# A change to a kernel

A Trainium2 kernel in Tile. Each change is traced through the code before it is run; then its result is given, and at the end why.

## The inputs

From the reference program:

~~~python
D_MODEL = 1024
BATCH = 1
SEQ = 1024
DEPTH = 2
DEC_BATCH = 1
DEC_SEQ = 64
PAST_LEN = 512
CHUNK = 64
N_AB = (DEPTH + 1) // 2
N_CD = DEPTH // 2
EPS = 1e-6
NEG_INF = -1e30
H_A = 4
DK_A = 128
DV_A = 128
ROPE_BASE = 10000.0
H_B = 4
DH_B = 64
DV_B = 2 * DH_B
T5_BUCKETS = 32
T5_MAX_DIST = 128
Q_BLOCK = 128
H_C = 8
DH_C = 64
BAND_CHUNKS = 8
C_WINDOW = BAND_CHUNKS * CHUNK
REL_CLIP = 128
H_D = 8
P_D = 64
D_INNER = H_D * P_D
G_D = 2
N_D = 128
CONV_D = 4
CONV_DIM_D = D_INNER + 2 * G_D * N_D
D_FF = 2816
CONV_F = 3
AB_SPLITS = (H_A * DK_A, H_A * DK_A, H_A * DV_A, H_A * DV_A, H_B * 2 * DH_B, H_B * 2 * DH_B, H_B * DV_B)
D_IN_AB = sum(AB_SPLITS)
D_OUT_AB = H_A * DV_A + H_B * DV_B
CD_SPLITS = (H_C * DH_C, H_C * DH_C, H_C * DH_C, D_INNER, CONV_DIM_D, H_D)
D_IN_CD = sum(CD_SPLITS)
D_OUT_CD = H_C * DH_C + D_INNER
kernel_name = 'streaming_hybrid_retention_diffattn_band_ssd'
~~~

The reference program's inputs, by name, type and shape:

~~~text
x_prompt: float32 [1, 1024, 1024]
x_sample: float32 [1, 64, 1024]
cache_ret_state: float32 [1, 1, 4, 128, 128]
cache_b_k: float32 [1, 1, 512, 4, 128]
cache_b_v: float32 [1, 1, 512, 4, 128]
cache_c_k: float32 [1, 1, 512, 8, 64]
cache_c_v: float32 [1, 1, 512, 8, 64]
state_d_conv: float32 [1, 1, 3, 1024]
state_d_ssm: float32 [1, 1, 8, 64, 128]
state_ffn_conv: float32 [2, 1, 2, 2816]
c_prompt: float32 [1, 1024]
c_sample: float32 [1, 1024]
w_mod: float32 [2, 1024, 6144]
b_mod: float32 [2, 6144]
norm_g: float32 [2, 2, 1024]
final_g: float32 [1024]
t5_table: float32 [32, 4]
w_in_ab: float32 [1, 1024, 3584]
w_out_ab: float32 [1, 1024, 1024]
ret_gn: float32 [1, 512]
lam_q: float32 [1, 2, 64]
lam_k: float32 [1, 2, 64]
diff_gn: float32 [1, 128]
w_in_cd: float32 [1, 1024, 3080]
w_out_cd: float32 [1, 1024, 1024]
rel_table: float32 [1, 257, 8]
d_conv_w: float32 [1, 4, 1024]
d_conv_b: float32 [1, 1024]
d_dt_bias: float32 [1, 8]
d_a_log: float32 [1, 8]
d_skip: float32 [1, 8]
d_norm_g: float32 [1, 512]
w_up: float32 [2, 1024, 5632]
ffn_conv_w: float32 [2, 3, 2816]
ffn_conv_b: float32 [2, 2816]
w_down: float32 [2, 2816, 1024]
~~~

## The kernel

This version passes the check below. Parts that the changes do not touch are left out, as marked.

~~~python
import math
from contextlib import ExitStack
import numpy as np
import concourse.bass as bass
import concourse.tile as tile
from concourse import mybir
F32 = mybir.dt.float32
F32R = mybir.dt.float32r
AF = mybir.ActivationFunctionType
ALU = mybir.AluOpType
AX = mybir.AxisListType
PSUM = bass.MemoryType.PSUM
DRAM = bass.MemoryType.DRAM
P = 128
D = 1024
KT = 8
SEQ = 1024
DEC = 64
DFF = 2816
NF = DFF // P
NPAIR = NF // 2
# ... lines 22 to 34 left out
WU = 2112
NWA = 10
TOK = 1088
HALF = 544
SM = 480
DN = [384, 384, 320]
PIECES = [[(0, 0, 384, 2, 0)], [(0, 384, 544, 2, 0), (1, 0, 224, 162, 0)], [(1, 224, 480, 2, 0), (1, 480, 544, 260, 1)]]
NST = 6
NFM = [12, 9]
# ... lines 44 to 51 stand in the diff
NLO = 2
NG = 4
LA = [4, 1]
# ... lines 55 to 64 left out
VL = 6
CLD = 1
NW = 8
# ... lines 68 to 71 left out
BW = [1.478, 2.848, 2.025, 3.0]
# ... lines 73 to 77 left out
def const_arrays():
    c = np.zeros((P, C_END), np.float64)
    i = np.arange(P)
    c[:, C_ID:C_ID + P] = np.eye(P)
    c[:, C_J:C_J + P] = np.eye(P)[::-1]
# ... lines 83 to 90 left out
    half = 64
# ... lines 92 to 108 left out
class PsPools:
    def __init__(self, tc, stack, spec, shared):
        self.t = {tag: (stack.enter_context(tc.tile_pool(name=f"ps_{tag}", bufs=b, space=PSUM, reuse_waits="tile")), shape) for tag, b, shape in spec}
# ... lines 112 to 115 left out
    def tile(self, tag, name):
        if tag == "g":
            turn = self.turns[self.n % len(self.turns)]
            self.n += 1
            if turn:
                return self.shared.tile([P, 512], F32, tag="gs", name=name)
        if tag not in self.t:
            return self.shared.tile([P, 512], F32, tag="gs", name=name)
        p, shape = self.t[tag]
        return p.tile(shape, F32, tag=tag, name=name)
def build(ctx, tc, A, O, stop=None):
    nc = tc.nc
    V, S, G, T = nc.vector, nc.scalar, nc.gpsimd, nc.tensor
    SY = nc.sync
    def pool(name, bufs=1, space=None, stack=ctx):
        kw = {} if space is None else {"space": space}
        return stack.enter_context(tc.tile_pool(name=name, bufs=bufs, reuse_waits="tile", **kw))
    cp = pool("cp")
    wrp = pool("wrp", 2)
# ... lines 135 to 138 left out
    def stt(out, in0, scalar, in1, op0, op1, **kw):
        V.scalar_tensor_tensor(out=out, in0=in0, scalar=scalar, in1=in1, op0=op0, op1=op1, **kw)
    def dram1(name, rows, cols):
        return dp.tile([rows, cols], F32, name=name, tag=name)
# ... lines 143 to 150 left out
    gmod = [cp.tile([P, KT, 2], F32, name=f"gmod{i}") for i in range(4)]
    nlam = cp.tile([P, 1], F32, name="nlam")
    fo = [cp.tile([P, 2, 2, NF], F32, name=f"fo{l}") for l in range(2)]
    SY.dma_start(out=ident, in_=A["cst"][:, C_ID:C_ID + P])
# ... lines 155 to 157 left out
    def w_src(w, c0, n):
        return w[:, c0:c0 + n].rearrange("(k p) n -> p k n", p=P)
    def load_raw(src, k, n, parts=1):
        raw = wrp.tile([P, WU], F32, tag="raw", name="raw")
        v = raw[:, :k * n].rearrange("p (k n) -> p k n", n=n)
        SY.dma_start(out=v, in_=src)
        return raw
    def split_w(raw, sz, urgent=False):
        hi = wsp.tile([P, WU], F32R, tag="whi", name="whi")
        lo = wsp.tile([P, WU], F32R, tag="wlo", name="wlo")
        n = 2 if urgent else 1
        for i in range(n):
            eng = V if urgent and i == 0 else G
            sl = slice(sz * i // n, sz * (i + 1) // n)
            S.copy(hi[:, sl], raw[:, sl])
            eng.tensor_tensor(out=lo[:, sl], in0=raw[:, sl], in1=hi[:, sl].bitcast(F32), op=ALU.subtract)
        return hi, lo
    def load_cols(w, c0, n=256, urgent=False):
        hi, lo = split_w(load_raw(w_src(w, c0, n), KT, n), KT * n, urgent)
        return [t[:, :KT * n].rearrange("p (k n) -> p k n", n=n) for t in (hi, lo)]
    def load_rows(w, r0):
        src = w[r0:r0 + 256, :].rearrange("(k p) n -> p k n", p=P)
        hi, lo = split_w(load_raw(src, 2, D), 2 * D)
        return [t[:, :2 * D].rearrange("p (k n) -> p k n", n=D) for t in (hi, lo)]
    def gemm_fm(ps, w, mo, a, n, ks=KT, first=True, last=True, b=2):
# ... lines 183 to 190 left out
    def fm_parts(ps, w, mo, a, n, b=2):
        whi, wlo = w
        ahi, alo = a
        mms = []
# ... lines 195 to 197 left out
        for i, (lt, rh) in enumerate(mms):
# ... lines 199 to 218 left out
    def act_tile(i, c, name=None):
        return hp.tile([P, KT, CA[c]], F32R, tag=f"h{i}{c}", name=name or f"h{i}{c}")
# ... lines 221 to 223 left out
            pair = [act_tile(i, c) for i in ("hi", "lo")]
# ... lines 225 to 252 left out
    def rstd_bcast(accs, c, dg, pp, tag="t", starts=None):
        ps = pp.tile("t", "nps")
# ... lines 255 to 259 left out
        V.tensor_scalar(out=r3, in0=ps[:, 0:3], scalar1=1.0 / D, scalar2=EPS, op0=ALU.mult, op1=ALU.add)
        G.tensor_tensor(out=r3, in0=r3, in1=mhalf[:, 0:3], op=ALU.pow)
        dv = dg[:, 0:3 * P].rearrange("p (j n) -> p j n", n=P)
        V.tensor_tensor(out=dv, in0=ident.unsqueeze(1).to_broadcast([P, 3, P]), in1=r3.unsqueeze(2).to_broadcast([P, 3, P]), op=ALU.mult)
        yield
        psb = pp.tile(tag, "nbc")
        T.matmul(out=psb[:, :3 * P], lhsT=ones, rhs=dg[:, :3 * P], start=True, stop=True)
# ... lines 267 to 273 left out
        hi, lo = a[c]
# ... lines 275 to 285 left out
        for _ in norm_steps(*args):
# ... lines 287 to 295 left out
    def load_params(st, pp, which):
# ... lines 297 to 311 left out
        for i in which:
            parts = spec[i]
# ... lines 314 to 323 left out
    fcw = [pT[1 + l][:, 0:66].rearrange("p (t f) -> p t f", f=NF) for l in range(2)]
    fcb = [pT[1 + l][:, 66:88] for l in range(2)]
# ... lines 326 to 357 left out
        V.tensor_reduce(out=m4, in_=ps.rearrange("p (j n) -> p j n", n=P), axis=AX.X, op=ALU.add)
        mod_bias(l, u, m4)
    def mod_steps(l, units, pp, stage):
        fin = None
        for u in units:
            src = mod_src(l, u)
            acc = None
            for j0 in range(0, KT, 2):
                rv = stage()[:, :512].rearrange("p (j n) -> p j n", n=256)
                SY.dma_start(out=rv, in_=src[:, j0:j0 + 2, :])
                yield
                if fin:
                    fin()
                    fin = None
                if acc is None:
                    acc = sm.tile([P, 2, 256], F32, tag="macc", name="macc", bufs=1)
                for s in range(2):
                    for j in range(j0, j0 + 2):
                        if j == 0:
                            V.tensor_scalar_mul(acc[:, s, :], rv[:, 0, :], cact[:, 0, s:s + 1])
                        else:
                            stt(acc[:, s, :], rv[:, j - j0, :], cact[:, j, s:s + 1], acc[:, s, :], ALU.mult, ALU.add)
            def fin(u=u, acc=acc):
                mod_sum(l, u, pp.tile("t", "mps"), [acc[:, s, :] for s in range(2)])
        yield
        fin()
    def mod_scale(l, i):
        sc = modT[l][:, 24 * i + 8:24 * i + 16, :]
        gb = normg[:, 2 * l + i, :].unsqueeze(2).to_broadcast([P, KT, 2])
        stt(gmod[2 * l + i], sc, 1.0, gb, ALU.add, ALU.mult)
    def sh_of(l, i):
        return modT[l][:, 24 * i:24 * i + 8, :]
    def gate_of(l, i):
        return modT[l][:, 24 * i + 16:24 * i + 24, :]
    xs_d = dram1("xspill", P, KT * XW).rearrange("p (k n) -> p k n", k=KT)
    def x_spill(x, c):
        SY.dma_start(out=xs_d[:, :, XO[c]:XO[c] + CN[c]], in_=x[c][:, :, :CN[c]])
# ... lines 395 to 400 left out
    def out_proj(w, a, gate, pp, resid, after, wts):
        def unit(u, c):
            for m in range(2):
                ps = pp.tile("g", "ops")
                gemm_fm(ps, wts[u], P * m, a[c], CN[c])
                resid(c, 2 * u + m, ps, gate)
        for u in range(2):
            unit(u, 2)
        for u in (2, 3):
            wts.append(load_cols(w, 256 * u))
        for c in range(3):
            unit(2, c)
            unit(3, c)
            after(c)
    yd = [[dram1(f"yd{l}{i}", NF * P, TOK).rearrange("(f p) n -> p f n", p=P) for i in range(2)] for l in range(2)]
# ... lines 416 to 422 stand in the diff
            for c in (2, 0, 1):
                for k in range(KT):
# ... lines 425 to 429 left out
                    SY.dma_start(out=xs_d[:, k, XO[c] + p0:XO[c] + p0 + hi - lo], in_=self.x[k][t][:, lo:hi])
        def resid(self, c, m, ps, gate):
# ... lines 432 to 438 stand in the diff
                acc = w("nacc")
                for k in ks:
                    sq = acc if k == ks[0] else w("nsq")
                    q = 0
                    for (t, lo, hi, p0, s) in PIECES[c]:
                        S.activation(out=sq[:, q:q + hi - lo], in_=self.x[k][t][:, lo:hi], func=AF.Square)
                        q += hi - lo
# ... lines 446 to 451 stand in the diff
                    next(gen)
            except StopIteration as e:
                rs = e.value
            self.spill(c)
            for k in range(KT):
                q = 0
                for (t, lo, hi, p0, s) in PIECES[c]:
                    v = self.x[k][t][:, lo:hi]
                    r0 = q if q + hi - lo <= 2 * P or n == 3 * P else 3 * P - (hi - lo)
                    stt(v, v, gm[:, k, s:s + 1], rs[:, r0:r0 + hi - lo], ALU.mult, ALU.mult)
                    S.activation(out=v, in_=v, func=AF.Identity, bias=sh[:, k, s:s + 1])
                    q += hi - lo
        def tags(self, c):
            ts = [act_tile(i, c, "bt").rearrange("p k n -> p (k n)") for i in ("hi", "lo")]
            return [t[:, HALF * i:HALF * (i + 1)] for i in range(5) for t in ts]
        def first_terms(self):
            self.ops = {1: [], 2: []}
# ... lines 469 to 486 stand in the diff
                V.tensor_tensor(out=t4, in0=x21, in1=t2, op=ALU.subtract)
# ... lines 488 to 497 stand in the diff
    def up_raw(l, f):
        raw = wrp.tile([P, WU], F32, tag="raw", name="raw")
# ... lines 500 to 573 stand in the diff
            for i in (1, 2):
                for b, e in ((0, SM), (SM + i, HALF)):
                    stt(e2f[:, b:e], s1f[:, 2 + b - i:2 + e - i], cw[2 - i], e2f[:, b:e], ALU.mult, ALU.add)
# ... lines 577 to 583 stand in the diff
                V.tensor_mul(ef, ef, uf)
                split(u[:, :HALF], e[:, :HALF], ef, G if t else V)
# ... lines 586 to 606 stand in the diff
                for m in range(KT):
                    ps = pp.tile("g", "dps")
                    mms = []
                    for (yhi, ylo), (whi, wlo) in parts:
                        for k in range(2):
                            wh, wl = whi[:, k, P * m:P * m + P], wlo[:, k, P * m:P * m + P]
                            mms += [(wh, yhi[:, k, cs]), (wh, ylo[:, k, cs]), (wl, yhi[:, k, cs])]
                    for i, (lt, rh) in enumerate(mms):
                        T.matmul(out=ps[:, :n], lhsT=lt, rhs=rh, start=(i == 0), stop=(i == len(mms) - 1))
                    for (b, e, s) in SEG[c]:
                        o = b - (4 if s else 2)
                        stt(x[c][:, m, b:e], ps[:, o:o + e - b], gate[:, m, s:s + 1], x[c][:, m, b:e], ALU.mult, ALU.add)
                    side.step()
                if js[-1] == NPAIR - 1:
                    after(c)
    def ffn_state(l, pp):
        ps = pp.tile("t", "fops")
        T.transpose(ps[:4 * NF, :P], fo[l].rearrange("p s t f -> p (s t f)"), ident)
        ft = sm.tile([P, P], F32, tag="ft", name="ft", bufs=1)
        S.copy(ft[:4 * NF, :], ps[:4 * NF, :P])
# ... lines 627 to 630 left out
    tn5 = dram1("tn5", P, 4 * 256)
    tnr = dram1("tnr", P, 8 * 256)
    def build_bias(pp, wk, kt):
        jr = kt()[:, :P]
        SY.dma_start(out=jr, in_=A["cst"][:, C_J:C_J + P])
        SY.dma_start(out=far5, in_=A["t5_table"][15].partition_broadcast(P))
        SY.dma_start(out=farr, in_=A["rel_table"][0, 256].partition_broadcast(P))
# ... lines 638 to 641 left out
        SY.dma_start(out=tab5, in_=A["t5_table"])
        G.memset(tab[:, 20:28], 0.0)
        SY.dma_start(out=tabr[:, 0:2, :], in_=A["rel_table"][0, 0:256, :].rearrange("(k p) h -> p k h", p=P))
        SY.dma_start(out=tabr[0:1, 2, :], in_=A["rel_table"][0, 256:257, :])
# ... lines 646 to 673 left out
    pgl = ctx.enter_context(tc.tile_pool(name="pgl", bufs=2, space=PSUM, reuse_waits="tile"))
# ... lines 675 to 678 left out
    pm = PsPools(tc, sta, [("s", 2, [P, 1024]), ("t", 2, [P, 512])], pgl)
# ... lines 680 to 685 left out
    def kt_(name="kt"):
        return mp.tile([P, 512], F32, tag="kt", name=name, bufs=NKT)
    def t9(tile_):
        return tile_[:, :9 * P].rearrange("p (t n) -> p t n", n=P)
    def load_two_raw(w, c0, c1):
        raw = wrp.tile([P, WU], F32, tag="raw", name="raw")
        v = raw[:, :2048].rearrange("p (k s n) -> p k s n", s=2, n=P)
        SY.dma_start(out=v[:, :, 0, :], in_=w_src(w, c0, P))
        SY.dma_start(out=v[:, :, 1, :], in_=w_src(w, c1, P))
# ... lines 695 to 697 left out
    def split_two(raw, urgent=False):
        hi, lo = split_w(raw, 2048, urgent)
# ... lines 700 to 707 left out
        for _ in main:
# ... lines 709 to 725 left out
    SY.dma_start(out=craw[:, 0, :], in_=A["c_prompt"].rearrange("o (p j) -> (o p) j", j=KT))
    SY.dma_start(out=craw[:, 1, :], in_=A["c_sample"].rearrange("o (p j) -> (o p) j", j=KT))
    cth = sm.tile([P, 2, KT], F32, tag="cth", name="cth", bufs=1)
    S.activation(out=cth, in_=craw, func=AF.Tanh, scale=0.5)
# ... lines 730 to 739 left out
    def early(i, c):
        t = hp.tile([P, KT, CA[c]], F32, tag=f"h{i}{c}", name=f"st{i}{c}").rearrange("p k n -> p (k n)")
        return [t[:, 1024 * j:1024 * (j + 1)] for j in range(3)]
    def mod_halves(u, halves):
        src = mod_src(0, u)
        out = []
        for i, h in enumerate(halves):
            hv = h.rearrange("p (j n) -> p j n", n=256)
# ... lines 748 to 771 left out
        ps = pm.tile("g", "mps")
        for j in range(KT):
            T.matmul(out=ps[:2, :256], lhsT=cact[:, j, :], rhs=hv[j // 4][:, j % 4, :], start=(j == 0), stop=(j == KT - 1))
        row = kt_("mrow")[:, :256]
# ... lines 776 to 802 left out
        V.tensor_scalar(out=r3, in0=r3, scalar1=1.0 / D, scalar2=EPS, op0=ALU.mult, op1=ALU.add)
        G.tensor_tensor(out=r3, in0=r3, in1=mhalf[:, 0:3], op=ALU.pow)
        dg = kt_("dg")
        V.tensor_tensor(out=dg[:, :384].rearrange("p (j n) -> p j n", n=P), in0=ident.unsqueeze(1).to_broadcast([P, 3, P]), in1=r3.unsqueeze(2).to_broadcast([P, 3, P]), op=ALU.mult)
        ps = pm.tile("t", "nbc")
        T.matmul(out=ps[:, :384], lhsT=ones, rhs=dg[:, :384], start=True, stop=True)
        S.copy(rstd[:, 384 * c:384 * c + 384], ps[:, :384])
    s0, s1, s2 = early("hi", 0), early("lo", 0), early("hi", 1)
    xs = [early("lo", 2), early("lo", 1), early("hi", 2)]
    hv = {}
    x_in(0, xs[0])
    hv[0] = mod_halves(0, s0[0:2])
    hv[1] = mod_halves(1, [s0[2], s1[0]])
    x_in(1, xs[1])
    hv[2] = mod_halves(2, s1[1:3])
    hv[3] = mod_halves(3, s2[0:2])
    wqk_raw = load_two_raw(wab, 0, 512)
    hv[4] = mod_halves(4, [s2[2], fm("m4")[:, :1024]])
    hv[5] = mod_halves(5, [fm("m5")[:, :1024], fm("m5")[:, :1024]])
# ... lines 822 to 830 left out
        raw6 = wrp.tile([P, WU], F32, tag="raw", name="m6")
        hv[6] = mod_halves(6, [raw6[:, 0:1024], raw6[:, 1024:2048]])
    wqk0 = split_two(wqk_raw, True)
    load6()
    raw7 = wrp.tile([P, WU], F32, tag="raw", name="m7")
    hv[7] = mod_halves(7, [raw7[:, 0:1024], raw7[:, 1024:2048]])
# ... lines 837 to 851 left out
        hi, lo = a[c]
# ... lines 853 to 868 left out
        SY.dma_start(out=xs_d[:, k, :], in_=xk[k][:, :XW])
# ... lines 870 to 872 left out
    SY.dma_start(out=lq, in_=A["lam_q"][0].partition_broadcast(P))
    SY.dma_start(out=lk, in_=A["lam_k"][0].partition_broadcast(P))
    V.tensor_mul(lq, lq, lk)
    le = sm.tile([P, 2], F32, tag="le", name="le", bufs=1)
    V.tensor_reduce(out=le, in_=lq, axis=AX.X, op=ALU.add)
    S.activation(out=le, in_=le, func=AF.Exp)
# ... lines 879 to 883 left out
        for g, (t0, t1) in enumerate(G9):
# ... lines 885 to 892 left out
        for t0, t1 in ((0, 2), (2, 4), (4, 6), (6, 8), (8, 9)):
# ... lines 894 to 904 left out
    SY.dma_start(out=cCOS[:, :NPAD], in_=A["cst"][:, C_COS:C_SIN])
    SY.dma_start(out=cSIN[:, :NPAD], in_=A["cst"][:, C_SIN:C_END])
    SY.dma_start(out=cab[:, 0:C_COS - C_DP], in_=A["cst"][:, C_DP:C_COS])
# ... lines 908 to 913 left out
        t1 = rp.tile([P, 386], F32, tag="rt", name="rt1", bufs=NRT)
        t2 = rp.tile([P, 386], F32, tag="rt", name="rt2", bufs=NRT)
# ... lines 916 to 919 left out
    def weave(main, fill, n=1.0, side=iter(()), ns=1.0):
        acc = accs = 0.0
        def sides():
            nonlocal accs
            accs += ns
            while accs >= 1.0:
                accs -= 1.0
                next(side, None)
        for wt in main:
            acc += n * (wt or 1.0)
            while acc >= 1.0:
                acc -= 1.0
                next(fill, None)
                sides()
        for _ in fill:
            sides()
    def proj_ret(h, out, pre=None):
# ... lines 937 to 951 left out
        for t0, t1 in ((0, 2), (2, 4), (4, 6), (6, 8), (8, 9)):
# ... lines 953 to 975 left out
        for tag, t0, t1 in groups:
# ... lines 977 to 986 left out
        SY.dma_start(out=states[:, 8, :], in_=A["cache_ret_state"][0, 0, h])
        for tag, t0, t1 in groups:
# ... lines 989 to 997 left out
        SY.dma_start(out=O["ret_p"][0, 0, h], in_=states[:, 7, :])
        SY.dma_start(out=O["ret_s"][0, 0, h], in_=rso)
        yield
        o = kd
        for tag, t0, t1 in groups:
            ps = pm.tile(tag, "ops")
# ... lines 1004 to 1017 left out
        G.tensor_scalar(out=rs, in0=mv[:, :, 1], scalar1=1.0, scalar2=EPS, op0=ALU.mult, op1=ALU.add)
        G.tensor_tensor(out=rs, in0=rs, in1=mhalf[:, :9], op=ALU.pow)
# ... lines 1020 to 1285 left out
    def load_mixed(am, parts):
        for c, k0, k1, on_dve in parts:
            d0, d1, p0, p1 = fm_cols(c)
            n = d1 - d0
            raw = wrp.tile([P, WU], F32, tag="raw", name="mxl")
# ... lines 1291 to 1296 left out
    vv_, qk_, rr_ = {}, {}, {}
# ... lines 1298 to 1320 left out
    for h in range(4):
        fill = proj_ret(h + 1, rr_) if h < 3 else chain(proj_v(0), proj_diff(0))
        if h == BH:
            fill = spread(fill, build_bias(pm, wk, kt_), BR)
        weave(core_ret(h, rr_.pop(h)), fill, RW[h], mside, MS[0])
    stb.close()
    qp = pool("qpab", stack=sta)
    q_buffers(QBS[0])
    late = ()
    for h in range(4):
        if h < 3:
            fill = proj_diff(h + 1)
            if h == 0:
                pv2 = proj_v(2)
                fill = chain(fill, take(pv2, VL))
            elif h == 1:
                fill = chain(pv2, fill)
        else:
# ... lines 1339 to 1342 left out
            late = (am, ready)
            fill = early_out(am, gate_of(0, 0), wts, fm, pm, ready)
        weave(diff_attention(h, qk_.pop(h), vv_.pop(h), *late), iter(()) if late else fill, DW[h], mside, MS[1])
        if late:
            for _ in fill:
                pass
    for _ in mside:
        pass
    mod_scale(0, 1)
    sta.close()
    def block_tail(l, wout, am, nxt, side, wts):
        def work(pool_, width, n):
            def w(name, dt=F32R):
                return pool_.tile([P, width], dt, tag="w", name=name, bufs=n)
            return w
# ... lines 1358 to 1381 stand in the diff
        fp = pool(f"fp{l}", stack=st)
        pp = PsPools(tc, st, [("g", 4, [P, 512]), ("t", 2, [P, 512])], pgl)
        w = work(fp, CW, ND)
# ... lines 1385 to 1397 stand in the diff
        if c == 0:
            acts1["w"] = load_two(wcd, 2560, 2816, True)
            acts1["h"] = []
        acts1["h"] += new_act(cs=(c,))
        if c < 2:
            norm_chunk(c, x, acts1["h"], gmod[2], sh_of(1, 0), pp, w)
        else:
            acts1["acc"] = []
            for i, _ in enumerate(norm_steps(c, x, acts1["h"], gmod[2], sh_of(1, 0), pp, w)):
                if i < 2:
                    acts1["acc"].append(pgl.tile([P, 512], F32, tag="gs", name="acc0"))
                    gemm_fm(acts1["acc"][-1], acts1["w"], P * len(acts1["acc"]) - P, acts1["h"][0], CN[0], b=0)
        x_spill(x, c)
    class Modulation:
        gen, n, every = None, 0, 1
        def start(self, units, pp, stage, every):
            self.gen = mod_steps(1, units, pp, stage)
            self.n, self.every = 0, every
        def step(self):
            self.n += 1
            if self.gen is not None and self.n % self.every == 0:
                next(self.gen, None)
        def end(self):
            for _ in self.gen or ():
                pass
# ... lines 1423 to 1427 left out
    mp = pool("mpcd", stack=sta)
    stb = ctx.enter_context(ExitStack())
    rp = pool("rpcd", stack=stb)
# ... lines 1431 to 1437 left out
    def kt_(name="kt"):
        return wa(name)[:, 0:512]
# ... lines 1440 to 1453 left out
    wl = mp.tile([P, 9, 8], F32, name="wl")
    dco = mp.tile([P, 2, 3, KT], F32, name="dco")
    def project_z(g):
        n = 264 if g == 0 else 256
        raw = wrp.tile([P, WU], F32, tag="raw", name="raw")
# ... lines 1459 to 1552 left out
    def scan_group(g, xs, bt, ct):
# ... lines 1554 to 1559 left out
        def local(t):
# ... lines 1561 to 1563 left out
            t1, t2, t3, t4 = wa("t1"), rows.pop(t), wa("t3"), wa("t4")
            xdt, xw = t1[:, 0:256], t1[:, 256:512]
            wt = t2[:, 0:512].rearrange("p (h n) -> p h n", n=P)
# ... lines 1567 to 1586 left out
        def update(t, st_):
            cs, xdt, xw, wt, y, zs, btok, yt = st_
            if t == 8:
                si = rp.tile([P, 260], F32, tag="st", name="si", bufs=NST)[:, :256]
                SY.dma_start(out=si.rearrange("p (j n) -> p j n", n=P), in_=A["state_d_ssm"][0, 0, hsl].rearrange("h p n -> (h p) n").rearrange("(j r) n -> r j n", r=P))
                states[7] = rp.tile([P, 260], F32, tag="st", name="st", bufs=NST)[:, :256]
                ps = pm.tile("t", "sips")
                for j in range(2):
                    T.transpose(ps[:, P * j:P * (j + 1)], si[:, P * j:P * (j + 1)], ident)
                S.copy(states[7], ps[:, :256])
            prev = states.pop(t - 1)
            ps = pm.tile("s", "pst")
            T.matmul(out=ps[:, 0:256], lhsT=btok, rhs=xw, start=True, stop=True)
            new = rp.tile([P, 260], F32, tag="st", name="st", bufs=NST)[:, :256]
            if prev is None:
                S.copy(new, ps[:, 0:256])
            else:
                G.tensor_tensor(out=v3(new), in0=v3(prev), in1=bc(elast[:, t, hsl], 64), op=ALU.mult)
                V.tensor_add(new, new, ps[:, 0:256])
            states[t] = final[t] = new
            py = pm.tile("t", "py")
            for h in range(4):
                T.matmul(out=py[:, 64 * h:64 * (h + 1)], lhsT=wt[:, h, :], rhs=xdt[:, 64 * h:64 * (h + 1)], start=True, stop=True)
            if prev is not None:
                T.matmul(out=py[:, 256:512], lhsT=ct[:, cs], rhs=prev, start=True, stop=True)
                V.tensor_mul(v3(yt), v3(py[:, 256:512]), bc(ecum[:, t, hsl], 64))
                G.tensor_add(yt, yt, y)
                V.tensor_add(y, yt, py[:, 0:256])
            else:
                V.tensor_add(y, y, py[:, 0:256])
            G.tensor_tensor(out=y, in0=y, in1=zs, op=ALU.mult)
            ss = sm.tile([P, 1], F32, tag="ss", name="ss", bufs=3)
            S.activation(out=zs, in_=y, func=AF.Square, accum_out=ss)
            G.tensor_scalar(out=ss, in0=ss, scalar1=1.0 / 1024.0, scalar2=EPS, op0=ALU.mult, op1=ALU.add)
            G.tensor_tensor(out=ss, in0=ss, in1=mhalf[:, :1], op=ALU.pow)
            V.tensor_scalar_mul(y, y, ss)
# ... lines 1623 to 1662 left out
    def proj_ssd(g):
        bc_ = project_x(lambda: load_two(wcd, 2560 + P * g, 2816 + P * g) if g else acts1["w"], (4 + g, 6 + g), px, ("bc", g), banks6(acts1["acc"]) if g == 0 else None)
        if g == 0:
            z_ = project_z(g)
            next(bc_)
            next(z_)
            for c in range(3):
                for _ in range(2):
                    next(bc_, None)
                for _ in range(3):
                    next(z_, None)
            for _ in chain(bc_, z_):
                pass
# ... lines 1676 to 1680 left out
    def proj_band(pr):
        if pr % 2 == 0:
            vv_[pr], vv_[pr + 1] = t9(fm("v")), t9(fm("v"))
            yield from v_cols(wcd, 1024 + P * pr, (vv_[pr], vv_[pr + 1]))
            for hh in (pr, pr + 1):
                hs2 = slice(2 * hh, 2 * hh + 2)
                SY.dma_start(out=O["cv_p"][0, 0, :, hs2, :].rearrange("(t p) h n -> p t (h n)", p=P), in_=vv_[hh][:, 4:8, :])
                SY.dma_start(out=O["cv_s"][0, 0, :, hs2, :].rearrange("p h n -> p (h n)"), in_=vv_[hh][:DEC, 8, :])
        hs = slice(2 * pr, 2 * pr + 2)
# ... lines 1690 to 1693 left out
                SY.dma_start(out=O["ck_p"][0, 0, P * (t0 - 4):P * (t0 - 4 + n), hs, :].rearrange("(t p) h n -> p t (h n)", p=P), in_=kt[:, :n, :])
                if c == 2:
                    SY.dma_start(out=O["ck_s"][0, 0, :, hs, :].rearrange("p h n -> p (h n)"), in_=kt[:DEC, n, :])
# ... lines 1697 to 1702 stand in the diff
    px.clear()
    ps = pm.tile("t", "dcps")
    T.transpose(ps[:48, :P], dco.rearrange("p s t f -> p (s t f)"), ident)
    dct = sm.tile([P, P], F32, tag="ft", name="dct", bufs=1)
    S.copy(dct[:48, :], ps[:48, :P])
    for s_, nm in ((0, "dconv_p"), (1, "dconv_s")):
        SY.dma_start(out=O[nm][0, 0].rearrange("t (f p) -> (t f) p", p=P), in_=dct[24 * s_:24 * s_ + 24, :])
    def band_attention(hp_, qk, v, am=None, ready=None):
# ... lines 1711 to 1722 left out
        for m in range(2):
# ... lines 1724 to 1728 left out
            tb.append(tbm)
        def first(i, qj):
# ... lines 1731 to 1735 left out
            e = [wa("e") for _ in range(2)]
# ... lines 1737 to 1754 left out
        def second(i, e, r, nb, o):
            last = 64 if i == 8 else P
# ... lines 1757 to 1778 left out
        for i0, cnt in order:
            for i in range(i0, i0 + cnt):
# ... lines 1781 to 1791 left out
                if n_i == n8 - (CKL[1] if am else 0):
                    cv_["k"] = [wa("kc", dt=F32R)[:, 0:512] for _ in range(2)]
                    cache_kt(cv_["r"], cv_["k"])
                    yield
                def tail(i=i, i0=i0, cnt=cnt, st_=st_):
                    yield from second(i, *st_, ogs[i0][:, P * (i - i0):P * (i - i0 + 1)])
                    if i == i0 + cnt - 1:
                        if am:
# ... lines 1800 to 1802 left out
                            done.append(fin)
                        else:
                            done.append(lambda: out_tiles(hp_, ogs[i0], i0, cnt))
                pend.append(tail)
# ... lines 1807 to 1810 left out
        while done:
            done.pop(0)()
    stb.close()
    qp = pool("qpcd", stack=sta)
    q_buffers(QBS[1])
    late = ()
    for pr in range(4):
        if pr < 3:
            fill = proj_band(pr + 1)
        else:
            am = new_act(mixed=True)
            wts = [load_cols(A["w_out_cd"][0], 256 * u) for u in range(2)]
            load_mixed(am, MXC)
# ... lines 1824 to 1830 stand in the diff
    sta.close()
    fg = {}
    def finale(c, x, pp, w):
        if c == 0:
            fg["g"] = wrp.tile([P, WU], F32, tag="raw", name="fing")
            SY.dma_start(out=fg["g"][:, :D], in_=A["final_g"].partition_broadcast(P))
        for t in range(9):
# ... lines 1838 to 1841 left out
            if t % 3 == 0:
                ys = early("hi", c)
# ... lines 1844 to 1846 left out
            for hf in range(2):
                ps = pp.tile("g", "yps")
# ... lines 1849 to 1851 left out
                pss.append(ps)
# ... lines 1853 to 1855 left out
            for hf in range(2):
                sl = slice(512 * hf, 512 * hf + 512)
                stt(yo[:n, sl], pss[hf][:n, :], ss[:n, 0:1], fg["g"][:n, sl], ALU.mult, ALU.mult)
            SY.dma_start(out=(O["y_prompt"][0, P * t:P * (t + 1), :] if t < 8 else O["y_sample"][0]), in_=yo[:n, :D])
    block_tail(1, A["w_out_cd"][0], am, finale, Modulation(), wts).close()
_INS = ['x_prompt', 'x_sample', 'cache_ret_state', 'cache_b_k', 'cache_b_v', 'cache_c_k', 'cache_c_v', 'state_d_conv',
        'state_d_ssm', 'state_ffn_conv', 'c_prompt', 'c_sample', 'w_mod', 'b_mod', 'norm_g', 'final_g', 't5_table',
        'w_in_ab', 'w_out_ab', 'ret_gn', 'lam_q', 'lam_k', 'diff_gn', 'w_in_cd', 'w_out_cd', 'rel_table', 'd_conv_w',
        'd_conv_b', 'd_dt_bias', 'd_a_log', 'd_skip', 'd_norm_g', 'w_up', 'ffn_conv_w', 'ffn_conv_b', 'w_down']
# ... lines 1865 to 1887 left out
~~~

## The check

Each version is built for the chip and then run in the instruction-level simulator with its race detector on. The run must end, and the outputs must be finite and agree with the reference within bounds. A version can fail by a data race, a semaphore race, a deadlock, NaN or inf, wrong values, a read of memory that it has not written, or a refusal by the build. The simulator fills memory that was never written with NaN and refuses most reads of bytes that still belong to an earlier tile. Tile gives a tile its slot at its first write; tiles of one tag take their slots in the order in which the code first writes them, while other ready work may be reordered; a deadlock over slots is found when the kernel is built.

## Change 1, to the kernel above

~~~diff
--- before.py
+++ after.py
@@ -44,8 +44,11 @@
 NKT = 5
 NRT = 3
 MS = [0.475, 1.0]
-FS = 3
-MU = 10
+FS = 7
+MU = (4, 8)
+MC = (0.42, 0.42, 0.42)
+NPRE = 8
+YT = (0, 1, 2, 0, 1, 2, 0, 1, 0, 2)
 RW = [5.148, 7.987, 5.2, 5.2]
 BH = 1
 BR = 5
@@ -416,7 +419,9 @@
     class Halves:
         def __init__(self, pool_):
             self.pool = pool_
-            self.x = [[self.row(F32) for t in range(2)] for k in range(KT)]
+            self.x = [None] * KT
+            for k in (0, 4, 1, 5, 2, 6, 3, 7):
+                self.x[k] = [self.row(F32) for t in range(2)]
         def row(self, dt=F32R):
             return self.pool.tile([P, HALF], dt, tag="row", name="row", bufs=NROW)
         def load(self):
@@ -432,7 +437,7 @@
             for (t, lo, hi, p0, s) in PIECES[c]:
                 v = self.x[m][t][:, lo:hi]
                 stt(v, ps[:, p0:p0 + hi - lo], gate[:, m, s:s + 1], v, ALU.mult, ALU.add)
-        def norm(self, c, gm, sh, pp, w):
+        def norm(self, c, gm, sh, pp, w, between=None):
             n = DN[c]
             accs = []
             for eng, ks in ((G, range(NG)), (V, range(NG, KT))):
@@ -446,6 +451,8 @@
                     if sq is not acc:
                         eng.tensor_tensor(out=acc[:, :n], in0=acc[:, :n], in1=sq[:, :n], op=ALU.add)
                 accs.append(acc)
+            if between:
+                between()
             gen = rstd_bcast(accs, c, w("dg"), pp, starts=(0, P, n - P))
             try:
                 while True:
@@ -469,18 +476,16 @@
             self.spare = self.tags(0)
             for p, k0 in ((1, 0), (2, 4)):
                 for k in range(4):
-                    pair = [self.row() if p == 1 else self.spare.pop(0) for _ in range(2)]
+                    pair = [self.row() if p == 2 else self.spare.pop(0) for _ in range(2)]
                     split(*pair, self.x[k0 + k][0], V if k % 2 else G)
                     self.ops[p].append(pair)
         def last_terms(self, w):
             r1, r2 = self.tags(1), self.tags(2)
             self.ops.update({5: [], 6: [], 7: [], 3: [], 4: []})
-            self.spare += r1[6:]
-            r1[6:] = r2[8:]
-            self.spare += [self.row(), self.row()]
+            self.early, self.spare = self.spare, r1[8:] + r2[6:]
             for k in range(4):
                 (x11, x12), (x21, x22) = self.x[k], self.x[4 + k]
-                t1, t3, t2, t4 = (w(f"t{i}") for i in (1, 3, 2, 4))
+                t1, t3, t2, t4 = (w(f"t{i}")[:, :HALF] for i in (1, 3, 2, 4))
                 V.tensor_tensor(out=t3, in0=x22, in1=x12, op=ALU.subtract)
                 V.tensor_tensor(out=t2, in0=t3, in1=x11, op=ALU.add)
                 G.tensor_tensor(out=t1, in0=x12, in1=x11, op=ALU.subtract)
@@ -488,10 +493,11 @@
                 for p, src, eng in ((6, t2, V), (3, x22, G), (5, t1, G), (7, t3, V), (4, t4, V)):
                     pair = []
                     for _ in range(2):
-                        lst = {6: r2, 5: r1}.get(p, self.spare)
+                        lst = {6: self.early or r2, 5: r1}.get(p, self.spare)
                         pair.append(lst.pop(0) if lst else self.row())
                     split(*pair, src, eng)
                     self.ops[p].append(pair)
+                yield
     def split(hi, lo, src, eng):
         S.copy(hi, src)
         eng.tensor_tensor(out=lo, in0=src, in1=hi.bitcast(F32), op=ALU.subtract)
@@ -500,74 +506,120 @@
         for i, c0 in enumerate((DFF + P * f, P * f)):
             SY.dma_start(out=raw[:, 1024 * i:1024 * (i + 1)].rearrange("p (k n) -> p k n", n=P), in_=w_src(A["w_up"][l], c0, P))
         return raw
-    def up_terms(raw, first, tmp=None):
+    def up_terms(raw, tmp, first, early=True):
         hi, lo = [wsp.tile([P, WU], F32R, tag=t, name=t) for t in ("whi", "wlo")]
         a11, a12, a21, a22 = [raw[:, 512 * i:512 * (i + 1)] for i in range(4)]
         h = [hi[:, 512 * i:512 * (i + 1)] for i in range(4)]
         v = [lo[:, 512 * i:512 * (i + 1)] for i in range(4)]
         if first:
             V.tensor_tensor(out=a21, in0=a11, in1=a21, op=ALU.subtract)
-            split(h[0], v[0], a11, G)
+            if early:
+                split(h[0], v[0], a11, G)
             V.tensor_tensor(out=tmp, in0=a22, in1=a21, op=ALU.subtract)
             split(h[1], v[1], tmp, G)
-            split(h[2], v[2], a12, G)
             V.tensor_tensor(out=a11, in0=tmp, in1=a11, op=ALU.add)
-            split(h[3], v[3], a11, G)
-            V.tensor_tensor(out=a12, in0=a12, in1=tmp, op=ALU.subtract)
-            return {p: (h[i], v[i]) for i, p in enumerate((1, 6, 2, 5))}
-        for i, t in enumerate((a21, a12, a22)):
-            split(h[i], v[i], t, G)
-        return {p: (h[i], v[i]) for i, p in enumerate((7, 3, 4))}
-    def ffn_up(l, hv, pp, w, tmp, side):
+            split(h[2], v[2], a11, G)
+            return {p: (h[i], v[i]) for i, p in enumerate((1, 6, 5))}
+        split(h[0], v[0], a21, G)
+        if early:
+            split(h[1], v[1], a12, G)
+        split(h[2], v[2], a22, G)
+        V.tensor_tensor(out=a12, in0=a12, in1=tmp, op=ALU.subtract)
+        split(h[3], v[3], a12, G)
+        return {p: (h[i], v[i]) for i, p in enumerate((7, 2, 4, 3))}
+    def product(hv, wt, p, ps, first, last):
+        hi, lo = wt[p]
+        for t in range(2):
+            mms = []
+            for k in range(4):
+                wh, wl = hi[:, P * k:P * k + P], lo[:, P * k:P * k + P]
+                bh, bl = (b[:, 272 * t:272 * t + 272] for b in hv.ops[p][k])
+                mms += [(wh, bh), (wh, bl), (wl, bh)]
+            for i, (lt, rh) in enumerate(mms):
+                T.matmul(out=ps[t], lhsT=lt, rhs=rh, start=(first and i == 0), stop=(i == len(mms) - 1), skip_group_check=not first)
+    gd = [[dram1(f"gd{l}{i}", P, NPRE * 546).rearrange("p (f n) -> p f n", n=546) for i in range(2)] for l in range(2)]
+    def ffn_pre(l, hv, pp, w):
+        for f0 in range(0, NPRE, 2):
+            raw = wrp.tile([P, WU], F32, tag="raw", name="raw")
+            for i in range(2):
+                SY.dma_start(out=raw[:, 1024 * i:1024 * (i + 1)].rearrange("p (k n) -> p k n", n=P), in_=w_src(A["w_up"][l], DFF + P * (f0 + i), P))
+            hi, lo = split_w(raw, 2048)
+            yield
+            ps, gs, es = [], [], []
+            for i in range(2):
+                ps.append([pp.tile("g", "pa")[:, 0:272] for _ in range(2)])
+                product(hv, {1: [t[:, 1024 * i:1024 * i + 512] for t in (hi, lo)]}, 1, ps[i], True, False)
+                gs.append(w("gs"))
+                for t in range(2):
+                    S.copy(gs[i][:, 2 + 272 * t:274 + 272 * t], ps[i][t])
+            for i in range(2):
+                f = f0 + i
+                cw = [fcw[l][:, j, f:f + 1] for j in range(3)]
+                product(hv, {2: [t[:, 1024 * i + 512:1024 * i + 1024] for t in (hi, lo)]}, 2, ps[i], False, True)
+                e = w("es")
+                G.memset(e[:, HALF:HALF + 2], 0.0)
+                for t in range(2):
+                    S.activation(out=e[:, 272 * t:272 * t + 272], in_=ps[i][t], func=AF.Identity, scale=cw[2], bias=fcb[l][:, f:f + 1])
+                S.copy(gs[i][:, 0:2], ps[i][1][:, 270:272])
+                SY.dma_start(out=gd[l][0][:, f, :], in_=gs[i][:, 0:546])
+                for j in (1, 2):
+                    for t in range(2):
+                        v = e[:, 272 * t + j:272 * t + 272 + j]
+                        stt(v, ps[i][t], cw[2 - j], v, ALU.mult, ALU.add)
+                S.activation(out=e[:, :HALF], in_=e[:, :HALF], func=AF.Gelu_apprx_tanh)
+                SY.dma_start(out=gd[l][1][:, f, :HALF], in_=e[:, :HALF])
+            yield
+    def ffn_up(l, hv, pp, w, tmp, side, last):
         raw = up_raw(l, 0)
-        wt = up_terms(raw, True, tmp())
-        def product(p, ps, first, last):
-            hi, lo = wt[p]
-            for t in range(2):
-                mms = []
-                for k in range(4):
-                    wh, wl = hi[:, P * k:P * k + P], lo[:, P * k:P * k + P]
-                    bh, bl = (b[:, 272 * t:272 * t + 272] for b in hv.ops[p][k])
-                    mms += [(wh, bh), (wh, bl), (wl, bh)]
-                for i, (lt, rh) in enumerate(mms):
-                    T.matmul(out=ps[:, t, :], lhsT=lt, rhs=rh, start=(first and i == 0), stop=(i == len(mms) - 1), skip_group_check=not first)
+        tm = tmp()
+        wt = up_terms(raw, tm, True, NPRE == 0)
         def bank2(name):
-            return pp.tile("s", name).rearrange("p (t n) -> p t n", n=512)[:, :, 0:272]
+            t = pp.tile("s", name).rearrange("p (t n) -> p t n", n=512)[:, :, 0:272]
+            return t, [t[:, i, :] for i in range(2)]
         def half(t, o=0):
             return t[:, o:o + HALF].rearrange("p (t n) -> p t n", n=272)
         for f in range(NF):
             nxt = up_raw(l, f + 1) if f + 1 < NF else None
-            wt.update(up_terms(raw, False))
+            wt.update(up_terms(raw, tm, False, f >= NPRE))
             cw = [fcw[l][:, i, f:f + 1] for i in range(3)]
             cb = fcb[l][:, f:f + 1]
             s1, u2, e1 = w("s1"), w("u2"), w("e1")
             s1f, u2f, e1f = (t.bitcast(F32) for t in (s1, u2, e1))
-            pa = bank2("pa")
-            product(1, pa, True, False)
-            S.copy(half(s1f, 2), pa)
-            pb = bank2("pb")
-            product(6, pb, True, False)
-            V.tensor_tensor(out=half(u2f), in0=half(s1f, 2), in1=pb, op=ALU.add)
-            product(2, pa, False, True)
-            G.memset(e1f[:, HALF:HALF + 2], 0.0)
-            S.activation(out=half(e1f), in_=pa, func=AF.Identity, scale=cw[2], bias=cb)
-            S.copy(s1f[:, 0:2], pa[:, 1, 270:272])
-            for i in (1, 2):
-                stt(half(e1f, i), pa, cw[2 - i], half(e1f, i), ALU.mult, ALU.add)
-            S.activation(out=e1f[:, :HALF], in_=e1f[:, :HALF], func=AF.Gelu_apprx_tanh)
-            product(5, pb, False, False)
+            if f < NPRE:
+                SY.dma_start(out=s1f, in_=gd[l][0][:, f, :])
+                SY.dma_start(out=e1f[:, :HALF], in_=gd[l][1][:, f, :HALF])
+            else:
+                pa, pas = bank2("pa")
+                product(hv, wt, 1, pas, True, False)
+                S.copy(half(s1f, 2), pa)
+            pys = [pp.tile("t", "py")[:, 0:272] for _ in range(2)]
+            product(hv, wt, 6, pys, True, True)
+            for t in range(2):
+                V.tensor_tensor(out=u2f[:, 272 * t:272 * t + 272], in0=s1f[:, 2 + 272 * t:274 + 272 * t], in1=pys[t], op=ALU.add)
+            pb, pbs = bank2("pb")
+            product(hv, wt, 5, pbs, True, False)
             u4 = w("u4")
             u4f = u4.bitcast(F32)
-            V.tensor_tensor(out=half(u4f), in0=half(s1f, 2), in1=pb, op=ALU.add)
+            V.tensor_tensor(out=half(u4f), in0=half(u2f), in1=pb, op=ALU.add)
+            pe_, pes = bank2("pe")
+            product(hv, wt, 7, pes, True, False)
+            V.tensor_tensor(out=half(u4f), in0=half(u4f), in1=pe_, op=ALU.add)
             if nxt is not None:
-                raw = nxt
-                wt.update(up_terms(raw, True, tmp()))
+                tm2 = tmp()
+                nwt = up_terms(nxt, tm2, True, f + 1 >= NPRE)
+            else:
+                last()
             side.step()
-            pe_ = bank2("pe")
-            product(7, pe_, True, False)
-            V.tensor_tensor(out=half(u4f), in0=half(u4f), in1=pe_, op=ALU.add)
-            product(3, pb, False, True)
-            V.tensor_tensor(out=half(s1f, 2), in0=half(s1f, 2), in1=pb, op=ALU.add)
+            if f >= NPRE:
+                product(hv, wt, 2, pas, False, True)
+                G.memset(e1f[:, HALF:HALF + 2], 0.0)
+                S.activation(out=half(e1f), in_=pa, func=AF.Identity, scale=cw[2], bias=cb)
+                S.copy(s1f[:, 0:2], pa[:, 1, 270:272])
+                for i in (1, 2):
+                    stt(half(e1f, i), pa, cw[2 - i], half(e1f, i), ALU.mult, ALU.add)
+                S.activation(out=e1f[:, :HALF], in_=e1f[:, :HALF], func=AF.Gelu_apprx_tanh)
+            product(hv, wt, 3, pbs, False, True)
+            V.tensor_tensor(out=half(s1f, 2), in0=half(u2f), in1=pb, op=ALU.add)
             e2 = w("e2")
             e2f = e2.bitcast(F32)
             S.activation(out=e2f[:, :HALF], in_=s1f[:, 2:2 + HALF], func=AF.Identity, scale=cw[2], bias=cb)
@@ -577,7 +629,7 @@
             V.tensor_add(e2f[:, SM:SM + 2], e2f[:, SM:SM + 2], fcor[l][:, f, :])
             G.tensor_copy(fo[l][:, :, :, f], s1f[:, HALF + 2 - 2 * DEC:HALF + 2].rearrange("p (s x) -> p s x", x=DEC)[:, :, DEC - 2:DEC])
             S.activation(out=e2f[:, :HALF], in_=e2f[:, :HALF], func=AF.Gelu_apprx_tanh)
-            product(4, pe_, False, True)
+            product(hv, wt, 4, pes, False, True)
             V.tensor_tensor(out=half(u2f), in0=half(u2f), in1=pe_, op=ALU.add)
             for t, (e, u) in enumerate(((e1, u2), (e2, u4))):
                 ef, uf = e.bitcast(F32)[:, :HALF], u.bitcast(F32)[:, :HALF]
@@ -586,21 +638,24 @@
                 for i, y in enumerate((u, e)):
                     SY.dma_start(out=yd[l][i][:, f, HALF * t:HALF * (t + 1)], in_=y.bitcast(F32)[:, :HALF])
             side.step()
-    def ffn_down(l, x, gate, pp, yp, before, after, side):
-        def load_y(j):
-            pair = []
-            for i, n in enumerate(("hi", "lo")):
-                if j < NPAIR - 1:
-                    t = act_tile(n, (j + 2) % 3, "y").rearrange("p k n -> p (k n)")[:, :2 * TOK].rearrange("p (k n) -> p k n", n=TOK)
-                else:
-                    t = yp.tile([P, 2, TOK], F32R, tag=f"y{n}", name="y")
-                SY.dma_start(out=t.bitcast(F32), in_=yd[l][i][:, 2 * j:2 * j + 2, :])
-                pair.append(t)
-            return pair
+            if nxt is not None:
+                raw, tm = nxt, tm2
+                wt.update(nwt)
+    def load_y(l, j, yp=None):
+        pair = []
+        for i, n in enumerate(("hi", "lo")):
+            if j < NPAIR - 1:
+                t = act_tile(n, YT[j], "y").rearrange("p k n -> p (k n)")[:, :2 * TOK].rearrange("p (k n) -> p k n", n=TOK)
+            else:
+                t = yp.tile([P, 2, TOK], F32R, tag=f"y{n}", name="y")
+            SY.dma_start(out=t.bitcast(F32), in_=yd[l][i][:, 2 * j:2 * j + 2, :])
+            pair.append(t)
+        return pair
+    def ffn_down(l, x, gate, pp, yp, before, after, side, part0):
         for js in [[j] for j in range(NPAIR - 2)] + [[NPAIR - 2, NPAIR - 1]]:
             if len(js) > 1:
                 before()
-            parts = [(load_y(j), load_rows(A["w_down"][l], 256 * j)) for j in js]
+            parts = [part0 if j == 0 else (load_y(l, j, yp), load_rows(A["w_down"][l], 256 * j)) for j in js]
             for c in range(3):
                 n = DN[c]
                 cs = slice(384 * c, 384 * c + n)
@@ -1358,24 +1413,32 @@
         with ExitStack() as st:
             hv = Halves(pool(f"xq{l}", stack=st))
             with ExitStack() as sn:
-                wn = work(pool(f"np{l}", stack=sn), HALF, NW)
+                wn = work(pool(f"np{l}", stack=sn), 546, NW)
                 def w(name):
                     return wn(name, F32)
                 pp = PsPools(tc, sn, [("g", 4, [P, 512]), ("t", 2, [P, 512])], pgl)
                 hv.load()
+                pre = ffn_pre(l, hv, pp, w)
                 def mid(c):
-                    hv.norm(c, gmod[2 * l + 1], sh_of(l, 1), pp, w)
+                    hv.norm(c, gmod[2 * l + 1], sh_of(l, 1), pp, w, (lambda: (next(pre), next(pre))) if c == 2 else None)
                     if c == 1:
                         hv.first_terms()
                 out_proj(wout, am, gate_of(l, 0), pp, hv.resid, mid, wts)
-                hv.last_terms(w)
+                next(pre)
+                next(pre)
+                for _ in hv.last_terms(w):
+                    next(pre, None)
+                for _ in pre:
+                    pass
             with ExitStack() as su:
                 up_ = pool(f"up{l}", stack=su)
                 pp = PsPools(tc, su, [("s", 3, [P, 1024])], pgl)
                 w = work(up_, 546, NU)
-                if l == 0:
-                    side.start(range(MU), pp, lambda: w("mh", F32), 1)
-                ffn_up(l, hv, pp, w, lambda: up_.tile([P, 512], F32, tag="s2", name="s2", bufs=1), side)
+                side.start(range(MU[0]) if l == 0 else range(20, 24), pp, lambda: w("mh", F32), 2)
+                part0 = []
+                def last():
+                    part0.append((load_y(l, 0), load_rows(A["w_down"][l], 0)))
+                ffn_up(l, hv, pp, w, lambda: up_.tile([P, 512], F32, tag="s2", name="s2", bufs=1), side, last)
                 side.end()
         st = ctx.enter_context(ExitStack())
         xp = pool(f"xp{l}", stack=st)
@@ -1385,13 +1448,12 @@
         x = x_load(xp)
         ffn_state(l, pp)
         if l == 0:
-            side.start(range(MU, 24), pp, lambda: fp.tile([P, 512], F32, tag="mh", name="mh", bufs=2), FS)
+            side.start(range(MU[0], sum(MU)), pp, lambda: fp.tile([P, 512], F32, tag="mh", name="mh", bufs=2), FS)
         def before():
             side.end()
             if l == 0:
                 mod_scale(1, 0)
-                mod_scale(1, 1)
-        ffn_down(l, x, gate_of(l, 1), pp, fp, before, lambda c: nxt(c, x, pp, lambda name, dt=F32: w(name, dt)), side)
+        ffn_down(l, x, gate_of(l, 1), pp, fp, before, lambda c: nxt(c, x, pp, lambda name, dt=F32: w(name, dt)), side, part0[0])
         return st
     acts1 = {}
     def to_layer1(c, x, pp, w):
@@ -1697,6 +1759,7 @@
         yield from project_qk(wcd, P * pr, 512 + P * pr, qk_, pr, kout)
     for _ in proj_ssd(0):
         pass
+    mside = mod_steps(1, range(sum(MU), 20), pm, lambda: kt_("mq"))
     weave(scan_group(0, px["x", 0], *px["bc", 0]), proj_ssd(1), SW[0])
     px.pop(("x", 0)), px.pop(("bc", 0))
     weave(scan_group(1, px["x", 1], *px["bc", 1]), proj_band(0), SW[1])
@@ -1824,7 +1887,10 @@
             ready = set()
             late = (am, ready)
             fill = early_out(am, gate_of(1, 0), wts, fm, pm, ready)
-        weave(band_attention(pr, qk_.pop(pr), vv_.pop(pr), *late), iter(()) if late else fill, BW[pr])
+            for _ in mside:
+                pass
+            mod_scale(1, 1)
+        weave(band_attention(pr, qk_.pop(pr), vv_.pop(pr), *late), iter(()) if late else fill, BW[pr], iter(()) if late else mside, 0 if late else MC[pr])
         if late:
             for _ in fill:
                 pass
~~~

### Trace

1. Hunks in order.
- Constants: FS 7, MU (4, 8), MC, NPRE 8, YT with 10 entries.
- `Halves.__init__`: tile() order of x.
- `norm`: hook `between`.
- `first_terms`/`last_terms`: placement of operand pairs over tags h{hi,lo}{0,1,2} and tag row; a yield per k.
- `up_terms`: product 2's weights move to the second call; flag `early`.
- `product` made common; new DRAM `gd`; new `ffn_pre` (pool np, PSUM "g", wrp, wsp).
- `ffn_up`: P6 into two "t" tiles, `pb` begins with P5, first 8 f read `gd`; `last()` loads part 0.
- `load_y` uses YT; `ffn_down` takes `part0`.
- `block_tail`: np width 546, modulation ranges.
- Band phase: `mside` for units 12..19; `mod_scale(1, 1)` moved.

2. Algebra. Formerly pb = P6+P5, u2 = P1+P6, u4 = P1+pb+P7, s1 = P1+P6+P5+P3. Now `u2f` = s1+P6, pb = P5, `u4f` = u2+pb+pe_ = P1+P6+P5+P7, then pb += P3 and `half(s1f, 2)` = u2+P5+P3. u2 += P7+P4 comes only after s1 and u4 have read it. The four results are identical.

3. Weights. First call: a21 = a11-a21, tmp = a22-a21, h[1] = tmp, a11 = tmp+a11, h[2] = a11, mapped to (1, 6, 5). Second: h[0] = a21 (7), h[1] = a12 (2), h[2] = a22 (4), then a12-tmp in h[3] (3). Does the late subtraction spoil P2? Its split precedes the subtraction. With `early` false h[0] of the first or h[1] of the second stays unwritten; P1 and P2 run in `ffn_up` only for f >= NPRE. f=7 calls the next first half with 8 >= 8, true; f=8 has second `early` true. No unwritten read.

4. tmp has bufs=1. tm of f is last read in the second `up_terms` at the top of f; tm2 is first written after P7 of f. At most one is live. Weight tiles: A (first) is read by 1, 6, 5, all before the next first tile C is written; B (second) is read through 4, before D at f+1. Two slots suffice, and `nwt` holds only 1, 6 and 5, so P2, P3, P4 still use the weights of f.

5. Are ops ready for `ffn_pre`? `first_terms` runs in mid(1). Half t=0 is covered by (0, 0, 384) and (0, 384, 544), both normalised by then. `between` fires at c=2: first next loads and splits, second runs P1 and P2 on ops[1] and ops[2], both filled. The out_proj weights' last use, unit(3, 2), precedes after(2). Trips: 4 blocks times 2 yields = 8; calls 2+2+4 = 8, and the drain ends the generator.

6. Values in `gd`. gs[2:546] = P1; gs[0:2] = last two columns of P1+P2, as `S.copy(s1f[:, 0:2], pa[:, 1, 270:272])` gives. e columns 0..543 come from Identity and 544..545 from memset; taps j=1,2 at t=0 write up to column 273, at t=1 up to 545. The Gelu follows. `DFF + P * (f0 + i)` matches the first half of `up_raw`, with 512 columns for k 0..3 and 512 for k 4..7. The DRAM tile is written for f 0..7 and read for f 0..7; the read of all 546 columns of gs is fully written, and e is stored and read on 544. Later e1 is read on `:HALF` only.

7. PSUM. np phase: four "pa" tiles live in "g" (4 banks plus turns into the shared 2), 8 banks in all. Each tile has its own bank: P1 starts it, P2 accumulates with start False, with nothing else starting in that bank. Up phase: "s" is 3 x 2 banks, "t" falls to shared with 2. pys needs both; the adds into u2 release them before the modulation's mps. pa, pb, pe_ are three "s" tiles. Each VectorE add has one PSUM input; GpSimd touches only SBUF in the new lines.

8. Operand pairs. tags(0) gives 10 pieces: 8 to ops[1], 2 remain as `early`. ops[2] takes 8 rows. p=6: 2 from early, 6 from r2[0:6]; `self.early or r2` is re-evaluated for each pop. p=5: r1[0:8]. spare = r1[8:] plus r2[6:] = 6 pieces. Is a piece given twice? r2 is popped exactly 6 times, so r2[6:] is only reached through spare. p=3,7,4 need 24, so 18 rows.

9. Rows. Final live rows are 8+18 = 26; formerly 8+2+16 = 26. So the hidden NROW already holds 26. k=0 now needs none. k=1 takes 2 beyond the 24 and the four of x[0], x[4]. k=2 takes x[1], x[5], then x[2] for p=4, after its t reads. k=3 takes x[6], x[3], x[7]; x22 of x[7] is read by the p=3 split before p=4 writes.

10. np ring NW=8. Block of pre: 2 gs + 2 es; last_terms: 4 t tiles, all read before the yield. At c=2, accs add 2 to 4. Nothing exceeds 8. Width 544 to 546 adds 64 bytes over 8 tiles, before padding.

11. `last()` at f=21 overwrites hhi0/hlo0. Their readers are P1 and one pair of P6, both issued earlier at f=21; P2 reads rows, P3 and P4 read r1, r2, rows. yd f 0,1 were written long before. YT[9]=2 and new_act(c=0,1) follow j=8 (0) and j=7 (1); c=2 comes after j=9's last matmul. Index 9 is the last one used.

12. Modulation. Unit u covers chunks 2u, 2u+1. Layer 0 completes 0..3 and 4..11: sh, scale and gate of block (1, 0) cover chunks 0..23. `mod_scale(1, 0)` follows `side.end()`. `mside` 12..19 covers chunks 24..39, drained before `mod_scale(1, 1)`; 20..23 covers the gate 40..47 and ends before `ffn_down`. Nothing is missing.

13. Does `kt_("mq")` starve the wa ring in the band phase? rv stays live from one side step to the next: one extra tile beside e, kc and the fills. The ring's bound and part of its users are in omitted lines, so the total cannot be formed; the printed lines show no cycle. In the up ring the live set s1, u2, e1, u4, e2, mh is six, as before.

14. Weighing: arithmetic, slots, banks and modulation coverage close. The riskiest new access is load_y(l, 0) over tags(0) while products remain; ops placement leaves only P1 and P6 there, already issued. The residual doubt is the wa ring. The forecast is a pass.

Verdict before the run: it passes the check (chance of passing: 77 in 100).

### Result

The version passed the check. It also gave the right result on a Trainium2 chip.

## Why change 1 passed

A near version read memory that it had not written, or went out of bounds:

~~~text
RuntimeError: Attempt to read data for sbuf tensor raw_7877 (id: 847) accessed memory that's partially uninitialized
~~~

From that version to this one:

~~~diff
--- before.py
+++ after.py
@@ -47,5 +47,5 @@
 FS = 7
 MU = (4, 8)
-MC = (1.0, 1.0, 1.0)
+MC = (0.42, 0.42, 0.42)
 NPRE = 8
 YT = (0, 1, 2, 0, 1, 2, 0, 1, 0, 2)
@@ -420,5 +420,7 @@
         def __init__(self, pool_):
             self.pool = pool_
-            self.x = [[self.row(F32) for t in range(2)] for k in range(KT)]
+            self.x = [None] * KT
+            for k in (0, 4, 1, 5, 2, 6, 3, 7):
+                self.x[k] = [self.row(F32) for t in range(2)]
         def row(self, dt=F32R):
             return self.pool.tile([P, HALF], dt, tag="row", name="row", bufs=NROW)
@@ -525,5 +527,5 @@
         V.tensor_tensor(out=a12, in0=a12, in1=tmp, op=ALU.subtract)
         split(h[3], v[3], a12, G)
-        return {p: (h[i], v[i]) for i, p in enumerate((7, 2, 3, 4))}
+        return {p: (h[i], v[i]) for i, p in enumerate((7, 2, 4, 3))}
     def product(hv, wt, p, ps, first, last):
         hi, lo = wt[p]
@@ -542,5 +544,5 @@
             for i in range(2):
                 SY.dma_start(out=raw[:, 1024 * i:1024 * (i + 1)].rearrange("p (k n) -> p k n", n=P), in_=w_src(A["w_up"][l], DFF + P * (f0 + i), P))
-            hi, lo = split_w(raw, WU)
+            hi, lo = split_w(raw, 2048)
             yield
             ps, gs, es = [], [], []
~~~

The easiest place to break was the new weight load in `ffn_pre`. Its raw tile is `[P, WU]`, 2112 columns wide, but the two DMAs into `raw[:, 1024 * i:1024 * (i + 1)]` write columns 0..2047. `hi, lo = split_w(raw, 2048)` reads exactly those. `product` then uses at most columns 0..2047 of `hi` and `lo`.

The near version called `split_w(raw, WU)`. With `urgent` false, its slice is 0..2111, so `S.copy` and the GpSimd subtract both touch 64 columns that no DMA wrote under this tile. The message, a partially uninitialized read of sbuf tensor `raw_7877`, fits that. It does not name the reading instruction; likely it is `S.copy(hi[:, sl], raw[:, sl])`, the first reader. The rule is the checker's: most reads are refused unless the bytes were written before under the same tile.

The map `(7, 2, 4, 3)` is a separate protection. `h[2]` holds a22 for product 4, and `h[3]` holds a12 minus tmp for product 3. The near version's `(7, 2, 3, 4)` swapped them, which by the code would give wrong values; that fault alone was not run. The `MC` and row-order hunks do not explain the message.

The trace in hindsight. Step 3 decided part of the case: it tied h[2] to 4 and h[3] to 3. Step 5 said of the pre-pass's load and split only "First next loads and splits" and did not compare the split width with the 2048 loaded columns against WU = 2112, so the risk that the near run exposed was not closed. Recounted and right: 8 yields, 6 spare pieces, 18 + 8 = 26 rows, 64 bytes, units 12..19 for chunks 24..39. Left-out lines carry step 4 (buffers of wsp), step 9 (NROW), step 10 (the middle of `rstd_bcast`) and step 13 (the wa ring). The pass settles the wa ring doubt for this build. The chip run gave the right result.

To carry over. When a change adds a caller of a helper that takes a width, compare that width with the columns the caller's DMAs write, not with the tile's allocated width; and match each entry of a rewritten operand map to the split that fills it.
